# A change to a kernel

A Trainium2 kernel in raw Bass. Each change is traced through the code before it is run; then its result is given, and at the end why.

## The inputs

From the reference program:

~~~python
D_MODEL = 2048
BATCH = 1
SEQ = 256
DEPTH = 2
DEC_BATCH = 1
DEC_SEQ = 64
PAST_LEN = 256
CHUNK = 64
N_A = (DEPTH + 1) // 2
N_C = DEPTH // 2
EPS = 1e-6
RET_HEADS = 8
RET_DK = 128
RET_DV = 128
RET_WIDTH = RET_HEADS * RET_DV
POOL_WINDOWS = (2, 4, 8, 16)
POOL_GROUPS = 4
POOL_WIDTH = D_MODEL // 2
POOL_GROUP_DIM = POOL_WIDTH // POOL_GROUPS
POOL_BUF = max(POOL_WINDOWS) - 1
IN_A = 2 * RET_HEADS * RET_DK + 2 * RET_WIDTH + POOL_WIDTH
ML_HEADS = 8
ML_DK = 128
ML_DV = 256
ML_QK = ML_HEADS * ML_DK
ML_V = ML_HEADS * ML_DV
ML_CONV = 4
IN_C = 2 * ML_QK + 2 * ML_V + 2 * ML_HEADS
D_FF = 5632
FFN_CONV = 3
kernel_name = 'streaming_retention_pool_mlstm_convffn'
_drawn_inputs = setup_inputs
def setup_inputs(seed: int = 0) -> dict:
    key = jax.random.key(seed)
    ks = iter(jax.random.split(key, 40))
    nrm = lambda shape, scale: scale * jax.random.normal(next(ks), shape, jnp.float32)
    return {
        'x_prompt': nrm((BATCH, SEQ, D_MODEL), 1.0),
        'x_sample': nrm((DEC_BATCH, DEC_SEQ, D_MODEL), 1.0),
        'state_ret': nrm((N_A, DEC_BATCH, RET_HEADS, RET_DK, RET_DV), 0.3),
        'cache_pool': nrm((N_A, DEC_BATCH, POOL_BUF, POOL_WIDTH), 1.0),
        'state_mlstm_C': nrm((N_C, DEC_BATCH, ML_HEADS, ML_DK, ML_DV), 0.3),
        'state_mlstm_n': nrm((N_C, DEC_BATCH, ML_HEADS, ML_DK), 0.3),
        'state_mlstm_m': nrm((N_C, DEC_BATCH, ML_HEADS), 1.0),
        'cache_mlstm_conv': nrm((N_C, DEC_BATCH, ML_CONV - 1, 2 * ML_QK), 1.0),
        'cache_ffn_conv': nrm((DEPTH, DEC_BATCH, FFN_CONV - 1, D_FF), 1.0),
        'norm_mix': 1.0 + nrm((DEPTH, D_MODEL), 0.02),
        'norm_ffn': 1.0 + nrm((DEPTH, D_MODEL), 0.02),
        'norm_final': 1.0 + nrm((D_MODEL,), 0.02),
        'w_in_a': nrm((N_A, D_MODEL, IN_A), D_MODEL ** -0.5),
        'w_pool': nrm((N_A, POOL_GROUPS, POOL_GROUP_DIM, POOL_GROUP_DIM), POOL_GROUP_DIM ** -0.5),
        'pool_scale': 1.0 + nrm((N_A, POOL_WIDTH), 0.1),
        'w_out_a': nrm((N_A, RET_WIDTH + POOL_WIDTH, D_MODEL), (RET_WIDTH + POOL_WIDTH) ** -0.5),
        'w_in_c': nrm((N_C, D_MODEL, IN_C), D_MODEL ** -0.5),
        'conv_c_w': nrm((N_C, ML_CONV, 2 * ML_QK), 0.5),
        'conv_c_b': nrm((N_C, 2 * ML_QK), 0.01),
        'b_i': nrm((N_C, ML_HEADS), 0.1),
        'b_f': jnp.linspace(3.0, 6.0, ML_HEADS, dtype=jnp.float32)[None, :] + nrm((N_C, ML_HEADS), 0.1),
        'ml_norm': 1.0 + nrm((N_C, ML_V), 0.02),
        'w_out_c': nrm((N_C, ML_V, D_MODEL), ML_V ** -0.5),
        'w_up': nrm((DEPTH, D_MODEL, D_FF), D_MODEL ** -0.5),
        'w_gate': nrm((DEPTH, D_MODEL, D_FF), D_MODEL ** -0.5),
        'ffn_conv_w': nrm((DEPTH, FFN_CONV, D_FF), 0.6),
        'ffn_conv_b': nrm((DEPTH, D_FF), 0.01),
        'w_down': nrm((DEPTH, D_FF, D_MODEL), D_FF ** -0.5),
    }
def setup_inputs(seed=0):
    import zlib
    import numpy as np
    out = dict(_drawn_inputs(seed))
    spreads = {}
    factors = {'norm_final': 2.91, 'ml_norm': 7.11, 'ffn_conv_b': 7.157}
    for name, (base, spread) in spreads.items():
        noise = np.random.default_rng([zlib.crc32(name.encode()), seed]).standard_normal(out[name].shape)
        drawn = base * np.exp(spread * noise) if base else spread * noise
        out[name] = __import__('jax').numpy.asarray(drawn.astype(out[name].dtype))
    for name, factor in factors.items():
        out[name] = (out[name] * factor).astype(out[name].dtype)
    return out
~~~

## The kernel

This version passes the check below. Parts that the changes do not touch are left out, as marked.

~~~python
from contextlib import ExitStack, contextmanager
import numpy as np
import concourse.bass as bass
from concourse import mybir
F32 = mybir.dt.float32
F32R = mybir.dt.float32r
ALU = mybir.AluOpType
ACT = mybir.ActivationFunctionType
P = 128
D_MODEL, SEQ, DEC_SEQ, PAST_LEN = 2048, 256, 64, 256
T = SEQ + DEC_SEQ
HEADS, DK = 8, 128
RET_DV, ML_DV = 128, 256
POOL_WIDTH, POOL_GROUPS, POOL_BUF = 1024, 4, 15
ML_CONV, FFN_CONV = 4, 3
D_FF, EPS = 5632, 1e-6
KT = D_MODEL // P
FT = D_FF // P
BLOCKS = (16, 16, 12)
RING = 4
UK, UM = 4, 2
UW = UK * UM * P
WIDE_LO = 512 - T
# ... lines 24 to 26 left out
U_OUTA = U_POOL + POOL_GROUPS * 4
U_FFN0 = U_OUTA + KT // UM * 4
# ... lines 29 to 32 left out
U_OUTC = U_ML + GATE_UNITS + HEADS * 12
U_FFN1 = U_OUTC + KT // UM * 4
# ... lines 35 to 37 left out
PR_OUTA = PR_POOL + POOL_GROUPS
PR_FFN0 = PR_OUTA + KT // UM
FFN_PAIRS = FT + len(BLOCKS) * KT // UM
FFN_GROUPS = FFN_PAIRS // 2
PR_ML = PR_FFN0 + FFN_PAIRS
PR_OUTC = PR_ML + HEADS * 3
PR_FFN1 = PR_OUTC + KT // UM
# ... lines 45 to 47 left out
        self.at, self.width = {}, 0
    def add(self, name, width):
        self.at[name] = (self.width, width)
# ... lines 51 to 60 left out
CON = Layout()
# ... lines 62 to 65 left out
class Count:
    def __init__(self, sem):
        self.sem, self.base, self.n, self.i, self.per = sem, 0, 0, None, 0
    def inc(self, ins):
        ins.then_inc(self.sem, 1)
        self.n += 1
    def value(self):
        known = self.base + self.n
        return known if self.i is None else self.i * self.per + known
@contextmanager
def counted(engine, trips, per):
    for c, k in per:
        assert c.i is None
        c.base, c.n = c.base + c.n, 0
    with engine.Fori(0, trips) as i:
        for c, k in per:
            c.i, c.per = i, k
        yield i
    for c, k in per:
        assert c.n == k, (c.sem, c.n, k)
        c.base, c.n, c.i, c.per = c.base + k * trips, 0, None, 0
class Unit:
# ... lines 88 to 93 left out
    def number(self, add=0):
        return self.first + add if self.i is None else self.i * self.per + (self.first + add)
    def turn(self, scale, add):
        known = self.first // RING * scale + add
        return known if self.i is None else self.i * (self.per // RING * scale) + known
# ... lines 99 to 101 left out
def trunk_kernel(nc, x_in, weights, w_pool_in, cols_in, consts_in, ret_tables_in, ret_state_in, ml_state_in,
                 y_out, ret_out, pool_out, c_out, m_out, conv_out, ffn_out, m_scratch):
    with ExitStack() as ctx:
        def sb(name, width, dt=F32, parts=P):
            return ctx.enter_context(nc.sbuf_tensor(name, [parts, width], dt))
        def sem(name):
# ... lines 108 to 114 stand in the diff
        con = sb("con", CON.width)
        rt = sb("rt", T)
# ... lines 117 to 123 stand in the diff
        def piece(width, restart=False):
            if restart:
                used[0] = 0
            at = used[0]
            used[0] += width
            assert used[0] <= WORK, used
            return work[:, at:at + width]
        EXT = POOL_BUF + SEQ + POOL_BUF + DEC_SEQ
        SC = SEQ + P + DEC_SEQ
        w_pool = piece(2048, restart=True)
        sin_r = piece(T)
        ret_table, ret_s0 = piece(RET_TABLE), piece(RET_DV)
        heads_only = used[0]
        first_sq = work[:, heads_only + 6 * T:heads_only + 6 * T + 16 * T]
        q_t, k_pad, q_swap, k_swap, cos_r = (piece(w) for w in (T, 3 * P, T, T, T))
        v_pad, z_g, tanh_g, gate = (piece(w) for w in (3 * P, T, T, T))
        k_t, v_t = k_pad[:, 0:T], v_pad[:, 0:T]
        k_tok, v_tok = piece(3 * P), piece(3 * P)
        s_t = piece(SC)
        q_dec = piece(DEC_SEQ)
        s_new = piece(2 * RET_DV)
        o_sq, o_std, o_rs, mix = (piece(T) for _ in range(4))
        pool_ext = piece(2 * EXT)
        assert 5 * T >= 4 * EXT
        pool_a, pool_b = (work[:, heads_only + n * EXT:heads_only + (n + 2) * EXT] for n in (0, 2))
        pooled = piece(2 * T)
        pool_rows = piece(8 * 2 * POOL_BUF)
        QE = 3 + SEQ + 3 + DEC_SEQ
# ... lines 152 to 155 left out
        qk_ext = piece(2 * QE, restart=True)
        qk_pad, qk_tanh = piece(2 * QP), piece(2 * QW)
        qk = qk_pad.rearrange("p (m t) -> p m t", m=2)[:, :, 0:QW]
        conv_rows = piece(16 * 2 * 3)
        g_rows, g_pair, g_tok = piece(TP), piece(TP), piece(TP)
        num_sq, h_n, o_tanh = piece(3 * ML_DV), piece(3 * ML_DV), piece(2 * T)
        g_i, g_f, g_e, g_u, g_l, g_b = (v[:, n * T:(n + 1) * T] for v in (num_sq, h_n, o_tanh) for n in (0, 1))
        g_m = piece(8)
        m_b = piece(TP)
        late_x, dw = piece(4 * P), piece(4 * P)
        sm_t = dw
        iw_b, q_iw = piece(DEC_SEQ), piece(P)
        kw_tok = piece(TP)
        vm_pad, vm_tok = piece(2 * TP), piece(3 * VW)
        c_in, c_new = piece(VW), piece(2 * VW)
        o_z = piece(2 * T)
        floor_, floor_sq, m_std, m_rs = (piece(3) for _ in range(4))
        GE = 2 + SEQ + 2 + DEC_SEQ
        GW = GE - 2
# ... lines 175 to 181 stand in the diff
        def z_tile(t):
            return z.rearrange("p (h k t) -> p h k t", h=2, k=KT)[:, :, t, :]
        def two(ap, width=T):
            return ap.rearrange("p (m t) -> p m t", m=2)
        def tile(ap, t):
            return ap[:, bass.ds(t * T, T)]
        def tiles(ap, t):
            return ap[:, bass.ds(t * T, 2 * T)]
        def high(ap, t):
            return ap[:, bass.ds(t * 2 * T, T)]
        def low(ap, t):
            return ap[:, bass.ds(t * 2 * T + T, T)]
        def highs(ap, t):
            return two(ap[:, bass.ds(t * 2 * T, 4 * T)], 2 * T)[:, :, 0:T]
        def lows(ap, t):
            return two(ap[:, bass.ds(t * 2 * T, 4 * T)], 2 * T)[:, :, T:2 * T]
        def col(name, i=0, at=0):
            return cols[:, bass.ds(i + (COL[name] + at), 1)]
        ident, ones = con[:, CON["ident"]:CON["ident"] + P], con[:, CON["ones"]:CON["ones"] + P]
# ... lines 201 to 204 left out
        gb = ctx.enter_context(nc.psum_tensor("gb", [P, 4, 512], F32))
        ab = ctx.enter_context(nc.psum_tensor("ab", [P, 4, 512], F32))
        def bank(b, m):
            return gb[:, 2 * b + m, 0:T]
        def banks(b):
            return gb[:, 2 * b:2 * b + 2, 0:T]
        def lows_of(b):
            return gb[:, 2 * b:2 * b + 2, T:T + WIDE_LO]
        left_bank = ab[:, 1, :].rearrange("p (u c) -> p u c", u=2)
        def both(ap):
            return ap.unsqueeze(1).to_broadcast([P, 2, T])
        def sems(text):
            return [sem(name) for name in text.split()]
# ... lines 218 to 220 left out
        zeros_ready, first_a_hi, first_w_hi, first_a, first_w = sems(
            "zeros_ready first_a_hi first_w_hi first_a first_w")
        mix_loaded, cols_loaded, con_loaded, w_pool_loaded, ret_table_loaded, ret_s0_loaded, c_loaded = sems(
            "mix_loaded cols_loaded con_loaded w_pool_loaded ret_table_loaded ret_s0_loaded c_loaded")
        ret_stored, c_stored, y_stored, rows_stored = sems("ret_stored c_stored y_stored rows_stored")
        hi_ready, lo_ready, unit_used, pair_taken = sems("hi_ready lo_ready unit_used pair_taken")
        a_hi_ready, a_ready, sq_done, pool_step = sems("a_hi_ready a_ready sq_done pool_step")
        norm_sum, norm_std, rt_ready = sems("norm_sum norm_std rt_ready")
        first_squares, first_sum, last_added, last_squares, z_ready, rt_half = sems(
            "first_squares first_sum last_added last_squares z_ready rt_half")
        dve_step, = sems("dve_step")
        qk_raw, qk_ready, ret_intra, v_tok_ready, ret_state, mix_ready = sems(
            "qk_raw qk_ready ret_intra v_tok_ready ret_state mix_ready")
        ret_scores, v_turned, ret_summed, ret_sq_sum = sems("ret_scores v_turned ret_summed ret_sq_sum")
        gate_tanh, ret_sq, ret_std, mix_hi = sems("gate_tanh ret_sq ret_std mix_hi")
        b_ready, = sems("b_ready")
        pooled_ready, pool_summed, pool_hi = sems("pooled_ready pool_summed pool_hi")
        conv_ready, up_ready, f_ready, gelu_ready, up_hi = sems("conv_ready up_ready f_ready gelu_ready up_hi")
        gates_dve, gates_act, gates_turned, gates_tok = sems(
            "gates_dve gates_act gates_turned gates_tok")
        rows_in_dram, m_loaded = sems("rows_in_dram m_loaded")
        qk_conv, qk_tanh_ready, qk_silu, late_ready, iw_ready, dw_ready, ml_intra, vm_tok_ready = sems(
            "qk_conv qk_tanh_ready qk_silu late_ready iw_ready dw_ready ml_intra vm_tok_ready")
        ml_scores, vm_turned, ml_summed, num_sq_ready, ml_state, ml_var, ml_std, ml_rs = sems(
            "ml_scores vm_turned ml_summed num_sq_ready ml_state ml_var ml_std ml_rs")
# ... lines 246 to 253 stand in the diff
                down_unit, down_pair = unit0 + 4 * k, pair0 + k
                out.append((f, k, unit0, pair0, down_unit, down_pair))
                unit0, pair0, f = down_unit + KT // UM * (k // UK), down_pair + KT // UM, f + k
            return out
        block = ctx.enter_context(nc.Block())
        @block.sync
        def _(sp):
            def load(u):
                if u.i is not None or u.first >= RING:
                    sp.wait_ge(lo_ready, u.number(1 - RING))
                sp.dma_start(raw[:, u.slot * UW:(u.slot + 1) * UW],
                             weights[bass.ds(u.number(), 1)].rearrange("o p n -> p (o n)"))\
# ... lines 266 to 270 left out
            def head_row(array, h):
                return array[bass.ds(h, 1)].rearrange("o p n -> p (o n)")
# ... lines 273 to 275 left out
            for k in range(UK):
                part = slice(k * UM * P, (k + 1) * UM * P)
# ... lines 278 to 316 left out
            def load_m(h):
                sp.dma_start(m_b, m_scratch[bass.ds(h, 1)].to_broadcast([P, TP])).then_inc(m_loaded, 16)
# ... lines 319 to 342 left out
            sp.wait_ge(f_ready, FT)
# ... lines 344 to 352 left out
        def _(pool):
            step = Count(pool_step)
            def add_square(t, sem_, at):
                pool.wait_ge(pool_step, step.value())
                pool.wait_ge(sem_, at)
                pool.wait_ge(cols_loaded, 16)
                step.inc(nc.gpsimd.tensor_tensor(sq_one[:], tile(x, t), tile(x, t), ALU.mult))
                pool.wait_ge(pool_step, step.value())
                step.inc(nc.gpsimd.tensor_tensor(sq_sum[:], sq_sum[:], sq_one[:], ALU.add))
            def squares(norm, pair, pairs=KT // 2):
                if norm > 1:
                    pool.wait_ge(norm_sum, norm)
                step.inc(nc.gpsimd.memset(sq_sum[:], 0.0))
                with counted(pool, pairs, [(step, 4)]) as i:
                    for m in range(2):
                        add_square(i * 2 + m, pair_taken, i + (pair + 1))
                pool.wait_ge(pool_step, step.value())
# ... lines 370 to 375 left out
        def _(pe):
            def unit(u, kg, groups, act, b, taken=None, outs=UM):
                pe.wait_ge(lo_ready, u.number(1))
                if kg == 0 and taken is not None:
                    pe.wait_ge(pair_taken, taken)
                for m in range(outs):
                    for k in range(UK):
                        at = u.slot * UW + (k * outs + m) * P
                        hi, lo = high(act, kg * UK + k), low(act, kg * UK + k)
                        for n, (w, v) in enumerate(((w_hi, hi), (w_hi, lo), (w_lo, hi))):
                            last = nc.tensor.matmul(bank(b, m), w[:, at:at + P], v,
                                                    start=kg == k == n == 0,
                                                    stop=kg == groups - 1 and k == UK - 1 and n == 2)
                last.then_inc(unit_used, 1)
            def left_of(u, q, quads, act):
                for k in range(UK):
                    t = (q * UK + k) * 2 * T + T + WIDE_LO
                    w = w_hi[:, u.slot * UW:(u.slot + 2) * UW].rearrange("p (u k c) -> p u k c", u=2, k=UK)
# ... lines 394 to 403 stand in the diff
                if q == 0:
                    pe.wait_ge(left_saved, group)
                last = left_of(u, q, quads, act)
                if final:
                    last.then_inc(left_summed, 1)
                def high_weights(p):
                    if q == 0:
                        pe.wait_ge(pair_taken, taken + p)
                    for m in range(UM):
                        for k in range(UK):
                            at, t = u.plus(p).slot * UW + (k * UM + m) * P, (q * UK + k) * 2 * T
                            nc.tensor.matmul(gb[:, 2 * p + m, :], w_hi[:, at:at + P], act[:, t:t + 512],
                                             start=q == k == 0, stop=False)
                def low_weights(p):
                    pe.wait_ge(lo_ready, u.number(p + 1))
                    for m in range(UM):
                        for k in range(UK):
                            at, t = u.plus(p).slot * UW + (k * UM + m) * P, (q * UK + k) * 2 * T
                            last = nc.tensor.matmul(bank(p, m), w_lo[:, at:at + P], act[:, t:t + T],
                                                    start=False, stop=final and k == UK - 1)
                    last.then_inc(unit_used, 1)
# ... lines 425 to 441 stand in the diff
                return nc.tensor.matmul(out, lhs, rhs, start=start, stop=stop)
            def first_norm():
                pe.wait_ge(con_loaded, 16)
                pe.wait_ge(first_sum, 1)
                small(ab[:, 0, 0:T], ones, first_sq[:, 0:T]).then_inc(norm_sum, 1)
            def norm(k):
                pe.wait_ge(sq_done, k)
                small(ab[:, 0, 0:T], ones, sq_sum[:]).then_inc(norm_sum, 1)
            def turn(out, src, width, parts=P):
                return nc.tensor.transpose(out, src, ident[0:parts, 0:parts])
# ... lines 452 to 505 left out
            def first_unit():
                for k in range(UK):
# ... lines 508 to 515 left out
                    for m in range(UM):
                        at, hi, lo = (k * UM + m) * P, high(a, k), low(a, k)
# ... lines 518 to 552 left out
            def out_pairs(unit0, pair0, after_step, before_step):
                for kg in range(4):
                    before_step(kg)
                    unit(Unit(unit0 + kg), kg, 4, b, 0, pair0 - 1)
                    after_step(kg)
                for kg in range(4):
                    unit(Unit(unit0 + 4 + kg), kg, 4, b, 1, pair0)
                with pe.Fori(0, KT // UM // 2 - 1) as i:
                    for p in range(2):
                        for kg in range(4):
                            unit(Unit(unit0 + 8 + 4 * p + kg, i, 8), kg, 4, b, p, i * 2 + (pair0 + 1 + p))
            def after_a(kg):
                if kg == 1:
                    pool_product(3)
            def before_a(kg):
# ... lines 568 to 574 stand in the diff
                        for q in range(4):
                            pe.wait_ge(a_ready, a_base + 2 * q + 2)
                            wide_quad(Unit(u0 + 2 * q), q, 4, a, p0 - 1, group)
                            if q == 1:
                                norm(k_norm)
                        done = 1
                    with pe.Fori(0, k // 2 - done) as i:
                        for q in range(4):
                            wide_quad(Unit(u0 + 8 * done + 2 * q, i, 8), q, 4, a, i * 2 + (p0 + 2 * done - 1),
                                      i + (group + done))
                    group += k // 2
                    quads = k // UK
                    for q in range(quads):
                        pe.wait_ge(f_ready, f_base + f // 2 + 2 * q + 2)
                        wide_quad(Unit(down_u + 2 * q), q, quads, b, down_p - 1, group)
                    if quads == 4:
                        with pe.Fori(0, 3) as i:
                            for q in range(4):
                                wide_quad(Unit(down_u + 8 + 2 * q, i, 8), q, 4, b, i * 2 + (down_p + 1), i + (group + 1))
                    else:
                        for g in range(1, 4):
                            for q in range(quads):
                                wide_quad(Unit(down_u + 2 * (quads * g + q)), q, quads, b, down_p + 2 * g - 1,
                                          group + g, last and g == 3)
                    group += 4
            ffn(U_FFN0, PR_FFN0, 1, 8, 0, 0)
# ... lines 601 to 706 left out
        def _(act):
            def split(u):
# ... lines 709 to 714 left out
                nc.scalar.activation(w_hi[:, at:at + UW], raw[:, at:at + UW], ACT.Copy).then_inc(hi_ready, 1)
            def a_upper(p, weight, sem_, at):
                act.wait_ge(sem_, at)
                act.wait_ge(mix_loaded if weight == "mix0" else cols_loaded, 16)
# ... lines 719 to 737 left out
            def ret_mix(h):
                act.wait_ge(mix_ready, h + 1)
                act.wait_ge(cols_loaded, 16)
                nc.scalar.activation(high(b, h), mix, ACT.Copy).then_inc(mix_hi, 1)
# ... lines 742 to 805 left out
            def out_pairs(unit0, pair0, weight, extra):
                for kg in range(4):
                    split(Unit(unit0 + AHEAD + kg))
                    extra(kg)
                with act.Fori(0, KT // UM - 1) as i:
                    for kg in range(4):
                        split(Unit(unit0 + AHEAD + 4 + kg, i, 4))
                        if kg == 1:
                            a_upper(i, weight, pair_taken, i + (pair0 + 1))
# ... lines 815 to 817 left out
            out_pairs(U_OUTA, PR_OUTA, "ffn0", extra_a)
# ... lines 819 to 821 left out
            def ffn_upper(g, t):
                act.wait_ge(up_ready, g + 1)
                act.wait_ge(cols_loaded, 16)
                nc.scalar.activation(highs(b, t), two(up), ACT.Copy).then_inc(up_hi, 1)
            def z_of(p):
                for m in range(2):
                    last = nc.scalar.activation(z_tile(p * 2 + m), two(tile(x, p * 2 + m), HALF), ACT.Copy,
                                                scale=col("final", p * 2, m))
# ... lines 830 to 836 stand in the diff
                    for j in range(8):
                        split(Unit(u0 + AHEAD + j))
                        if j == 1 and n == 0:
                            a_upper(KT // UM - 1, weight, pair_taken, p0)
                        if j == 3 and n == 0:
                            norm(k_norm)
                        if j == 6:
                            save_left(group)
                    with act.Fori(0, k // 2 - 1) as i:
                        for j in range(8):
# ... lines 847 to 851 left out
                            if j == 6:
                                save_left(i + (group + 1))
                    group += k // 2
                    quads = k // UK
                    final = n == len(BLOCKS) - 1
                    for j in range(2 * quads):
# ... lines 858 to 862 left out
                        if j == 2 * quads - 2:
                            save_left(group)
                    if quads == 4:
                        assert not final
                        with act.Fori(0, 3) as i:
                            for j in range(8):
                                split(Unit(down_u + AHEAD + 8 + j, i, 8))
                                if j == 6:
                                    save_left(i + (group + 1))
# ... lines 872 to 887 left out
                else:
                    act.wait_ge(pair_taken, down_p + KT // UM - 1)
# ... lines 890 to 908 left out
            def qk_tanh_of(h):
                act.wait_ge(qk_conv, h + 1)
                nc.scalar.activation(two(qk_tanh, QW), qk, ACT.Tanh, scale=0.5).then_inc(qk_tanh_ready, 1)
# ... lines 912 to 989 left out
            z_of(KT // UM - 1)
            norm(4)
        @block.vector
        def _(dve):
            step = Count(dve_step)
            V = nc.vector
            def own():
                dve.wait_ge(dve_step, step.value())
            def split(u):
# ... lines 999 to 1002 left out
                if u.i is None and U_GATES <= u.first < U_GATES + GATE_UNITS:
# ... lines 1004 to 1008 left out
            def a_lower(p, weight, ready):
                dve.wait_ge(a_hi_ready, ready)
                for m in range(2):
                    t = p * 2 + m
                    last = V.scalar_tensor_tensor(low(a, t), tile(x, t), col(weight, p * 2, m),
                                                  high(a, t).bitcast(F32), ALU.mult, ALU.subtract)
                last.then_inc(a_ready, 1)
            def norm(k):
                dve.wait_ge(norm_std, k + 1)
                V.reciprocal(rt[:], std[:]).then_inc(rt_ready, 1)
# ... lines 1019 to 1025 stand in the diff
                V.tensor_tensor(two(tiles(x, p * 2))[:, :, 0:WIDE_LO], lows_of(b),
                                two(tiles(x, p * 2))[:, :, 0:WIDE_LO], ALU.add).then_inc(pair_taken, 1)
                dve.wait_ge(pair_taken, taken)
            def add_to_x(p, b, units, taken):
                used(units)
                V.tensor_tensor(two(tiles(x, p * 2)), banks(b), two(tiles(x, p * 2)), ALU.add)\
                    .then_inc(pair_taken, 1)
                dve.wait_ge(pair_taken, taken)
            half = slice(0, P // 2), slice(P // 2, P)
            def ret_rotated(h, units, cos, sin):
                used(units)
                for dst, swap, m in ((q_t, q_swap, 0), (k_t, k_swap, 1)):
                    V.tensor_tensor(dst, bank(0, m), cos, ALU.mult)
# ... lines 1039 to 1051 left out
            def first_qk_scaled():
                dve.wait_ge(qk_raw, 1)
                V.tensor_tensor(q_t, q_t, rt[:], ALU.mult)
                V.tensor_tensor(k_t, k_t, rt[:], ALU.mult).then_inc(qk_ready, 1)
# ... lines 1056 to 1067 left out
            def ret_tail(h, j, stored=True):
                if j == 0:
                    used(h * 8 + 8)
                    V.tensor_tensor(v_t, bank(1, 0), rt[:], ALU.mult)
                    V.tensor_tensor(z_g, bank(1, 1), rt[:], ALU.mult).then_inc(pair_taken, 1)
# ... lines 1073 to 1098 left out
            def pool_steps(j, units):
# ... lines 1100 to 1104 left out
                ext, dst, other = two(pool_ext, EXT), two(pool_a, EXT), two(pool_b, EXT)
                s0 = POOL_BUF + SEQ + POOL_BUF
                src = banks(b)
# ... lines 1108 to 1119 left out
                src, width = ext, EXT
                for level in range(j + 1):
# ... lines 1122 to 1126 left out
                    src, dst, other = dst, other, dst
# ... lines 1128 to 1135 left out
                V.scalar_tensor_tensor(two(pooled)[:, :, SEQ:T], src[:, :, d0:d0 + DEC_SEQ], 1.0 / w,
                                       ext[:, :, s0:EXT], ALU.mult, ALU.subtract).then_inc(pooled_ready, 1)
# ... lines 1138 to 1143 left out
            def first_part(k):
# ... lines 1145 to 1154 left out
                at = slice(k * UM * P, (k + 1) * UM * P)
# ... lines 1156 to 1172 left out
            step.inc(V.tensor_tensor(first_sq[:, 0:w], first_sq[:, 0:w], first_sq[:, w:2 * w], ALU.add))
            own()
# ... lines 1175 to 1177 left out
            for w in (4 * T, 2 * T):
                step.inc(V.tensor_tensor(first_sq[:, 0:w], first_sq[:, 0:w], first_sq[:, w:2 * w], ALU.add))
                own()
            V.tensor_tensor(first_sq[:, 0:T], first_sq[:, 0:T], first_sq[:, T:2 * T], ALU.add).then_inc(first_sum, 1)
            split(Unit(10))
            for j in range(8):
                split(Unit(8 + AHEAD + j))
                if j == 0:
# ... lines 1186 to 1192 stand in the diff
                if j == 1:
                    ret_tail(0, 0)
                if j == 2:
                    ret_weigh(0)
                if j == 3:
                    ret_tail(0, 2)
                if j == 4:
                    ret_tail(0, 3, stored=False)
                if j == 5:
                    own()
# ... lines 1203 to 1208 left out
            with counted(dve, HEADS - 2, [(step, 2)]) as i:
# ... lines 1210 to 1223 left out
            def out_pairs(unit0, pair0, weight, a_base, before, extra):
                for kg in range(4):
                    before(kg)
                    split(Unit(unit0 + AHEAD + kg))
                    extra(kg)
                with dve.Fori(0, 3) as i:
                    for p in range(2):
                        for kg in range(4):
                            split(Unit(unit0 + AHEAD + 4 + 4 * p + kg, i, 8))
                            if kg == 0:
                                add_to_x(i * 2 + p, p, i * 8 + (unit0 + 4 + 4 * p), i * 2 + (pair0 + 1 + p))
                            if kg == 2:
                                a_lower(i * 2 + p, weight, i * 2 + (a_base + 1 + p))
                for kg in range(4):
                    split(Unit(unit0 + AHEAD + 28 + kg))
                    if kg == 0:
                        add_to_x(6, 0, unit0 + 28, pair0 + 7)
                    if kg == 2:
                        a_lower(6, weight, a_base + 7)
# ... lines 1243 to 1245 left out
                if kg == 2:
                    pool_lower(3)
            out_pairs(U_OUTA, PR_OUTA, "ffn0", 8, lambda kg: None, extra_a)
            def ffn_gate(layer, t, units, taken):
                ext = two(g_ext, GE)
                s0 = 2 + SEQ + 2
# ... lines 1252 to 1267 stand in the diff
                rows = ffn_rows[:, bass.ds(t * 4 + layer * FT * 4, 8)].rearrange("p (m g t) -> p m g t", m=2, g=2)
                for n in range(FFN_CONV):
                    for m in range(2):
                        w = col(f"ffn_w{layer}", t * 3, m * FFN_CONV + n)
                        if n == 0:
                            ins = V.tensor_scalar(conv[:, m, :], ext[:, m, 0:GW], w, col(f"ffn_b{layer}", t, m),
                                                  ALU.mult, ALU.add)
                        else:
                            if m == 0:
                                own()
                            ins = V.scalar_tensor_tensor(conv[:, m, :], ext[:, m, n:n + GW], w, conv[:, m, :],
                                                         ALU.mult, ALU.add)
                    if n < FFN_CONV - 1:
                        step.inc(ins)
                        src = ext[:, :, SEQ:SEQ + 2] if n == 0 else ext[:, :, GE - 2:GE]
                        V.tensor_scalar(rows[:, :, n, :], src, 1.0, None, ALU.mult)
                ins.then_inc(conv_ready, 1)
            def ffn_up(g, units, taken):
# ... lines 1286 to 1296 stand in the diff
                act_ = two(g_act, GW)
                V.tensor_tensor(two(up)[:, :, 0:SEQ], two(up)[:, :, 0:SEQ], act_[:, :, 0:SEQ], ALU.mult)
                V.tensor_tensor(two(up)[:, :, SEQ:T], two(up)[:, :, SEQ:T], act_[:, :, SEQ + 2:GW], ALU.mult)\
                    .then_inc(up_ready, 1)
# ... lines 1301 to 1307 stand in the diff
                    for j in range(8):
                        if j == 0 and n == 0:
                            add_to_x(KT // UM - 1, 1, u0, p0)
                        elif j == 0:
# ... lines 1312 to 1317 stand in the diff
                        if j == 3 and n == 0:
                            norm(k_norm)
                    with counted(dve, k // 2 - 1, [(step, 3)]) as i:
                        for j in range(8):
                            if j == 0:
                                ffn_up(i + g, i * 8 + (u0 + 8), i * 2 + (p0 + 2))
                            if j == 7:
# ... lines 1325 to 1338 stand in the diff
                            add_wide_to_x(0, 0, down_u + 2 * quads - 1, down_p + 1)
                        if j == 3:
                            ffn_lower(g + k // 2 - 1, k - 2)
                        split(Unit(down_u + AHEAD + j))
                        if j == 0:
                            ffn_conv(layer, f + k - 2, g + k // 2 - 1)
# ... lines 1345 to 1360 stand in the diff
                                    add_wide_to_x(2 * m, 0, down_u + 2 * quads * (m + 1) - 1, down_p + 2 * m + 1)
# ... lines 1362 to 1368 stand in the diff
            def gates(j):
                if j == 0:
                    used(U_GATES + GATE_UNITS)
                    V.tensor_tensor(g_i[H8, :], ab[H8, 1, 0:T], rt[H8, :], ALU.mult)
                    V.tensor_tensor(g_u[H8, :], ab[64:64 + HEADS, 1, 0:T], rt[64:64 + HEADS, :], ALU.mult)
                    V.tensor_tensor(g_f[H8, :], ab[32:32 + HEADS, 1, 0:T], rt[32:32 + HEADS, :], ALU.mult)
                    step.inc(V.tensor_tensor(g_l[H8, :], ab[96:96 + HEADS, 1, 0:T], rt[96:96 + HEADS, :], ALU.mult))
                    own()
                    V.scalar_tensor_tensor(g_i[H8, :], g_i[H8, :], cols[H8, COL["b_i"]:COL["b_i"] + 1], g_u[H8, :],
                                           ALU.add, ALU.add)
                    step.inc(V.scalar_tensor_tensor(g_f[H8, :], g_f[H8, :], cols[H8, COL["b_f"]:COL["b_f"] + 1],
                                                    g_l[H8, :], ALU.add, ALU.add))
                    own()
                    V.scalar_tensor_tensor(g_e[H8, :], g_f[H8, :], -1.0, g_f[H8, :], ALU.mult, ALU.max)\
                        .then_inc(gates_dve, 1)
                if j == 1:
# ... lines 1385 to 1388 left out
                    step.inc(V.reciprocal(g_e[H8, :], g_b[H8, :]))
                    own()
                    step.inc(V.tensor_tensor(g_u[H8, :], g_u[H8, :], g_e[H8, :], ALU.mult))
                if j == 2:
                    dve.wait_ge(gates_act, 2)
                    own()
                    step.inc(V.tensor_tensor(g_l[H8, :], g_l[H8, :], g_u[H8, :], ALU.subtract))
                    own()
                    step.inc(V.scalar_tensor_tensor(g_f[H8, :], g_f[H8, :], 0.0, g_l[H8, :], ALU.min,
                                                    ALU.subtract))
                    own()
# ... lines 1400 to 1419 left out
            def ml_qk(h, units, b):
                used(units)
                ext, z = two(qk_ext, QE), qk
                s0 = 3 + SEQ + 3
# ... lines 1424 to 1430 left out
                for n in range(ML_CONV):
                    for m in range(2):
# ... lines 1433 to 1436 left out
                        else:
                            if m == 0:
                                own()
                            ins = V.scalar_tensor_tensor(z[:, m, :], ext[:, m, n:n + QW], w, z[:, m, :],
# ... lines 1441 to 1443 left out
                    if n < 2:
                        src = ext[:, :, SEQ:SEQ + 3] if n == 0 else ext[:, :, QE - 3:QE]
                        V.tensor_scalar(rows[:, :, n, :], src, 1.0, None, ALU.mult)
                ins.then_inc(qk_conv, 1)
            def ml_silu(h):
                dve.wait_ge(qk_conv, h + 1)
                dve.wait_ge(qk_tanh_ready, h + 1)
                V.scalar_tensor_tensor(qk, two(qk_tanh, QW), 1.0, qk, ALU.add, ALU.mult).then_inc(qk_silu, 1)
# ... lines 1452 to 1468 left out
            def ml_v(h, units, b):
                used(units)
                V.tensor_tensor(two(vm_pad, TP)[:, :, 0:T], banks(b), both(rt[:]), ALU.mult).then_inc(pair_taken, 1)
# ... lines 1472 to 1503 left out
            def ml_o(h, units, b):
                used(units)
                V.tensor_tensor(two(o_z), banks(b), both(rt[:]), ALU.mult).then_inc(pair_taken, 1)
# ... lines 1507 to 1588 left out
            with counted(dve, HEADS // 2 - 1, [(step, 16)]) as i:
# ... lines 1590 to 1593 left out
                        if j == 0:
                            ml_o(i * 2 + (1 + d), first, 1 - d)
                        ml_tail(i * 2 + (1 + d), j)
                        ml_steps(i * 2 + (2 + d), j, first, d)
            def extra_c(kg):
                if kg == 0:
# ... lines 1600 to 1606 stand in the diff
            own()
            for m in range(2):
                t = x[:, (KT - 2 + m) * T:(KT - 2 + m) * T + WIDE_LO]
                V.tensor_tensor(t, lows_of(1)[:, m, :], t, ALU.add).then_inc(last_added, 1)
            dve.wait_ge(norm_std, 5)
            dve.wait_ge(z_ready, KT // UM)
            for tokens in range(2):
                at = slice(tokens * HALF, (tokens + 1) * HALF)
                V.reciprocal(rt[:, at], std[:, at]).then_inc(rt_half, 1)
                dve.wait_ge(rt_half, tokens + 1)
                for half in range(2):
                    y = y_piece(z, 2 * tokens + half).rearrange("p (k t) -> p k t", k=KT // 2)
                    V.tensor_tensor(y, y, rt[:, at].unsqueeze(1).to_broadcast([P, KT // 2, HALF]), ALU.mult)\
                        .then_inc(y_ready, 1)
    return nc
def shape_constants():
# ... lines 1623 to 1629 left out
        at, width = CON.at[name]
# ... lines 1631 to 1635 left out
    put("ident", np.eye(P))
# ... lines 1637 to 1655 left out
def kernel(**inputs):
# ... lines 1657 to 1681 left out
    for layer, at in ((0, U_FFN0), (1, U_FFN1)):
        f = 0
        for k in BLOCKS:
            rows = slice(f * P, (f + k) * P)
            gate, up = (units_of(a[n][layer][:, rows]).reshape(k // 2, 4, P, UW) for n in ("w_gate", "w_up"))
# ... lines 1687 to 1704 left out
        at, width = COL.at[name]
        cols[0:rows, at:at + width] = v.reshape(rows, width)
    for layer in range(2):
# ... lines 1708 to 1742 left out
    ffn = got["out_ffn"].reshape(P, 2, FT, 2, 2)
# ... lines 1744 to 1753 left out
~~~

## The check

Each version is built for the chip and then run in the instruction-level simulator with its race detector on. The run must end, and the outputs must be finite and agree with the reference within bounds. A version can fail by a data race, a semaphore race, a deadlock, NaN or inf, wrong values, a read of memory that it has not written, or a refusal by the build. The simulator fills memory that was never written with NaN and refuses most reads of bytes that still belong to an earlier tile.

## Change 1, to the kernel above

~~~diff
--- before.py
+++ after.py
@@ -108,7 +108,6 @@
             return ctx.enter_context(nc.semaphore(name))
         x = sb("x", KT * T)
         a, b = sb("a", KT * 2 * T, F32R), sb("b", KT * 2 * T, F32R)
-        left, ident_r = sb("left", 4 * P, F32R), sb("ident_r", P, F32R)
         raw = sb("raw", RING * UW)
         w_hi, w_lo = sb("w_hi", RING * UW, F32R), sb("w_lo", RING * UW, F32R)
         cols = sb("cols", COL.width)
@@ -117,7 +116,7 @@
         sq_sum, sq_one = sb("sq_sum", T), sb("sq_one", T)
         std = sb("std", T)
         ffn_rows = sb("ffn_rows", 2 * FT * 4)
-        WORK = 10600
+        WORK = 11240
         work = sb("work", WORK)
         used = [0]
         HALF = T // 2
@@ -175,7 +174,8 @@
         g_ext = piece(2 * GE, restart=True)
         g_conv, g_act = piece(2 * GW), piece(2 * GW)
         up = piece(2 * T)
-        low_part = piece(2 * WIDE_LO)
+        low_part = piece(2 * T)
+        left, left_t = piece(4 * P), piece(4 * P)
         sq_last, z = piece(2 * T), piece(KT * T)
         def y_piece(ap, g):
             return ap[:, g * KT // 2 * HALF:(g + 1) * KT // 2 * HALF]
@@ -246,8 +246,8 @@
         h_ready, h_turned, o_tanh_ready, ml_y, ml_y_hi, ml_b_ready = sems(
             "h_ready h_turned o_tanh_ready ml_y ml_y_hi ml_b_ready")
         y_ready, = sems("y_ready")
-        gate_scaled, ident_ready, left_summed, left_saved = sems(
-            "gate_scaled ident_ready left_summed left_saved")
+        gate_scaled, left_summed, left_saved, left_turned = sems(
+            "gate_scaled left_summed left_saved left_turned")
         def ffn_blocks(unit0, pair0):
             out, f = [], 0
             for k in BLOCKS:
@@ -394,10 +394,6 @@
                     last = nc.tensor.matmul(left_bank, act[:, t:t + P], w[:, :, k, :], start=q == k == 0,
                                             stop=q == quads - 1 and k == UK - 1)
                 return last
-            def turn_left(p):
-                for m in range(UM):
-                    nc.tensor.matmul(gb[:, 2 * p + m, WIDE_LO:T], left[:, (2 * p + m) * P:(2 * p + m + 1) * P],
-                                     ident_r[:], start=False, stop=False)
             def wide_quad(u, q, quads, act, taken, group, apart=False):
                 final = q == quads - 1
                 pe.wait_ge(hi_ready, u.number(2))
@@ -425,17 +421,10 @@
                 if apart and final:
                     for p in range(2):
                         high_weights(p)
-                        if p == 0:
-                            pe.wait_ge(left_saved, group + 1)
-                        turn_left(p)
                         low_weights(p)
                     return
                 for p in range(2):
                     high_weights(p)
-                if final:
-                    pe.wait_ge(left_saved, group + 1)
-                    for p in range(2):
-                        turn_left(p)
                 for p in range(2):
                     low_weights(p)
             def small(out, lhs, rhs, start=True, stop=True):
@@ -568,7 +557,6 @@
                 pe.wait_ge(b_ready, 4 * kg + 4)
             out_pairs(U_OUTA, PR_OUTA, after_a, before_a)
             def ffn(unit0, pair0, k_norm, a_base, f_base, group, last=False):
-                pe.wait_ge(ident_ready, 1)
                 for n, (f, k, u0, p0, down_u, down_p) in enumerate(ffn_blocks(unit0, pair0)):
                     done = 0
                     if n == 0:
@@ -830,7 +818,8 @@
                 last.then_inc(z_ready, 1)
             def save_left(group):
                 act.wait_ge(left_summed, group + 1)
-                nc.scalar.activation(left[:], ab[:, 1, :], ACT.Copy).then_inc(left_saved, 1)
+                act.wait_ge(left_turned, group)
+                nc.scalar.activation(left, ab[:, 1, :], ACT.Copy).then_inc(left_saved, 1)
             def ffn(unit0, pair0, k_norm, g0, weight, next_weight, group):
                 for n, (f, k, u0, p0, down_u, down_p) in enumerate(ffn_blocks(unit0, pair0)):
                     g = g0 + f // 2
@@ -1019,7 +1008,21 @@
                 dve.wait_ge(rt_ready, k + 1)
             def used(u_last):
                 dve.wait_ge(unit_used, u_last)
+            def turn_left(group, p=None):
+                dve.wait_ge(left_saved, group + 1)
+                own()
+                src, dst = (v.rearrange("p (m b t) -> p m b t", m=4, b=4) for v in (left, left_t))
+                for tokens in range(4):
+                    for feats in range(4):
+                        last = V.transpose(dst[feats * 32:(feats + 1) * 32, :, tokens, :],
+                                           src[tokens * 32:(tokens + 1) * 32, :, feats, :])
+                last.then_inc(left_turned, 1)
+                dve.wait_ge(left_turned, group + 1)
+                if p is not None:
+                    at = x[:, bass.ds(p * 2 * T, 4 * T)].rearrange("p (m t) -> p m t", m=4)[:, :, WIDE_LO:T]
+                    step.inc(V.tensor_tensor(at, at, left_t.rearrange("p (m t) -> p m t", m=4), ALU.add))
             def add_wide_to_x(p, b, units, taken):
+                own()
                 used(units)
                 step.inc(V.tensor_tensor(two(tiles(x, p * 2)), banks(b), two(tiles(x, p * 2)), ALU.add))
                 own()
@@ -1186,7 +1189,6 @@
                     norm(0)
                     V.memset(two(pool_ext, EXT)[:, :, 0:POOL_BUF], 0.0)
                     V.memset(v_pad[:, T:3 * P], 0.0)
-                    V.tensor_copy(ident_r[:], ident).then_inc(ident_ready, 1)
                     first_qk_scaled()
                     V.tensor_tensor(cos_r, con[:, CON["cos"]:CON["cos"] + T], rt[:], ALU.mult)
                     step.inc(V.tensor_tensor(sin_r, con[:, CON["sin"]:CON["sin"] + T], rt[:], ALU.mult))
@@ -1252,16 +1254,17 @@
                 V.tensor_scalar(ext[:, :, 2 + SEQ:s0],
                                 cols[:, bass.ds(t * 2 + COL[f"ffn_hist{layer}"], 4)]
                                 .rearrange("p (m t) -> p m t", m=2), 1.0, None, ALU.mult)
+                r, lo = both(rt[:]), two(low_part)
+                own()
+                V.tensor_tensor(lo[:, :, WIDE_LO:T], two(left_t[:, 0:2 * P], P), r[:, :, WIDE_LO:T], ALU.mult)
                 used(units)
-                r = both(rt[:])
-                own()
-                V.tensor_tensor(two(low_part, WIDE_LO), lows_of(0), r[:, :, 0:WIDE_LO], ALU.mult)
+                V.tensor_tensor(lo[:, :, 0:WIDE_LO], lows_of(0), r[:, :, 0:WIDE_LO], ALU.mult)
                 V.tensor_tensor(ext[:, :, 2:2 + SEQ], banks(0)[:, :, 0:SEQ], r[:, :, 0:SEQ], ALU.mult)
                 V.tensor_tensor(ext[:, :, s0:GE], banks(0)[:, :, SEQ:T], r[:, :, SEQ:T], ALU.mult)\
                     .then_inc(pair_taken, 1)
                 dve.wait_ge(pair_taken, taken)
-                V.tensor_tensor(ext[:, :, 2:2 + WIDE_LO], ext[:, :, 2:2 + WIDE_LO], two(low_part, WIDE_LO), ALU.add)\
-                    .then_inc(gate_scaled, 1)
+                V.tensor_tensor(ext[:, :, 2:2 + SEQ], ext[:, :, 2:2 + SEQ], lo[:, :, 0:SEQ], ALU.add)
+                V.tensor_tensor(ext[:, :, s0:GE], ext[:, :, s0:GE], lo[:, :, SEQ:T], ALU.add).then_inc(gate_scaled, 1)
             def ffn_conv(layer, t, g):
                 dve.wait_ge(gate_scaled, g + 1)
                 ext, conv = two(g_ext, GE), two(g_conv, GW)
@@ -1286,11 +1289,12 @@
                 used(units)
                 dve.wait_ge(gate_scaled, g + 1)
                 r = both(rt[:])
-                V.tensor_tensor(two(low_part, WIDE_LO), lows_of(1), r[:, :, 0:WIDE_LO], ALU.mult)
+                lo = two(low_part)
+                V.tensor_tensor(lo[:, :, 0:WIDE_LO], lows_of(1), r[:, :, 0:WIDE_LO], ALU.mult)
+                V.tensor_tensor(lo[:, :, WIDE_LO:T], two(left_t[:, 2 * P:4 * P], P), r[:, :, WIDE_LO:T], ALU.mult)
                 V.tensor_tensor(two(up), banks(1), r, ALU.mult).then_inc(pair_taken, 1)
                 dve.wait_ge(pair_taken, taken)
-                step.inc(V.tensor_tensor(two(up)[:, :, 0:WIDE_LO], two(up)[:, :, 0:WIDE_LO], two(low_part, WIDE_LO),
-                                         ALU.add))
+                step.inc(V.tensor_tensor(up, up, low_part, ALU.add))
             def ffn_product(g):
                 dve.wait_ge(gelu_ready, g + 1)
                 own()
@@ -1301,7 +1305,7 @@
             def ffn_lower(g, t):
                 dve.wait_ge(up_hi, g + 1)
                 V.tensor_tensor(lows(b, t), two(up), highs(b, t).bitcast(F32), ALU.subtract).then_inc(f_ready, 1)
-            def ffn(layer, unit0, pair0, k_norm, g0, weight, next_weight, a_base):
+            def ffn(layer, unit0, pair0, k_norm, g0, weight, next_weight, a_base, group):
                 V.memset(two(g_ext, GE)[:, :, 0:2], 0.0)
                 for n, (f, k, u0, p0, down_u, down_p) in enumerate(ffn_blocks(unit0, pair0)):
                     g = g0 + f // 2
@@ -1312,6 +1316,8 @@
                             add_wide_to_x(KT // UM - 1, 1, u0, p0)
                         if j == 7:
                             ffn_gate(layer, f, u0 + 7, p0 + 1)
+                        if j == 6:
+                            turn_left(group)
                         split(Unit(u0 + AHEAD + j))
                         if j == 2 and n == 0:
                             a_lower(KT // UM - 1, weight, a_base)
@@ -1325,14 +1331,18 @@
                                 ffn_gate(layer, i * 2 + (f + 2), i * 8 + (u0 + 15), i * 2 + (p0 + 3))
                             if j == 3:
                                 ffn_lower(i + g, i * 2)
+                            if j == 6:
+                                turn_left(i + (group + 1))
                             split(Unit(u0 + AHEAD + 8 + j, i, 8))
                             if j == 0:
                                 ffn_conv(layer, i * 2 + f, i + g)
                             if j == 1:
                                 ffn_product(i + g)
+                    group += k // 2
                     quads = k // UK
-                    final = n == len(BLOCKS) - 1
                     for j in range(2 * quads):
+                        if j == 2 * quads - 2:
+                            turn_left(group, 0)
                         if j == 0:
                             ffn_up(g + k // 2 - 1, down_u, down_p)
                         if j == 2 * quads - 1:
@@ -1345,16 +1355,20 @@
                         if j == 1:
                             ffn_product(g + k // 2 - 1)
                     if quads == 4:
-                        with counted(dve, 3, [(step, 2)]) as i:
+                        with counted(dve, 3, [(step, 3)]) as i:
                             for j in range(8):
                                 if j == 0:
                                     add_wide_to_x(i * 2 + 1, 1, i * 8 + (down_u + 8), i * 2 + (down_p + 2))
                                 if j == 7:
                                     add_wide_to_x(i * 2 + 2, 0, i * 8 + (down_u + 15), i * 2 + (down_p + 3))
+                                if j == 6:
+                                    turn_left(i + (group + 1), i * 2 + 2)
                                 split(Unit(down_u + AHEAD + 8 + j, i, 8))
                     else:
                         for m in range(1, 4):
                             for j in range(2 * quads):
+                                if j == 2 * quads - 2:
+                                    turn_left(group + m, 2 * m)
                                 if j == 0:
                                     add_wide_to_x(2 * m - 1, 1, down_u + 2 * quads * m, down_p + 2 * m)
                                 if j == 2 * quads - 1:
@@ -1362,7 +1376,8 @@
                                 split(Unit(down_u + AHEAD + 2 * quads * m + j))
                                 if j in (2, 3) and next_weight:
                                     a_lower(2 * m - 4 + j, next_weight, a_base + 2 * m - 3 + j)
-            ffn(0, U_FFN0, PR_FFN0, 1, 0, "ffn0", "mix1", 16)
+                    group += 4
+            ffn(0, U_FFN0, PR_FFN0, 1, 0, "ffn0", "mix1", 16, 0)
             H8 = slice(0, HEADS)
             C_S = 0.25 * DK ** -0.5
             ends = slice(SEQ - 1, T, DEC_SEQ)
@@ -1600,7 +1615,7 @@
                     ml_o(HEADS - 1, U_OUTC, 1)
                 ml_tail(HEADS - 1, kg)
             out_pairs(U_OUTC, PR_OUTC, "ffn1", 24, lambda kg: None, extra_c)
-            ffn(1, U_FFN1, PR_FFN1, 3, FT // 2, "ffn1", None, 32)
+            ffn(1, U_FFN1, PR_FFN1, 3, FT // 2, "ffn1", None, 32, FFN_GROUPS)
             used(UNITS)
             for m in range(2):
                 step.inc(V.tensor_tensor(tile(x, KT - 2 + m), bank(1, m), tile(x, KT - 2 + m), ALU.add))
~~~

### Trace

1. The diff, hunk by hunk.
 - `left`, `ident_r` leave their own SBUF tensors; `WORK` goes 10600 to 11240.
 - `low_part` grows to 2*T; `left`, `left_t` become work pieces, which shifts `sq_last` and `z`.
 - Semaphore `ident_ready` goes, `left_turned` comes.
 - PE: `turn_left`, both its waits on `left_saved` at `group + 1`, and the `ident_ready` wait go.
 - ACT: `save_left` also waits `left_turned`.
 - DVE: `turn_left` does sixteen block transposes, optionally adding into x; `add_wide_to_x` gains `own()`.
 - DVE: the `ident_r` copy goes; `ffn_gate` and `ffn_up` scale `left_t`.
 - DVE `ffn` takes `group`, calls `turn_left`; the down loop counts 3 steps.

2. Space. Removed 4*128+128 = 640 columns, added 640 to `work`: the total is unchanged. FFN pieces, with GE = 324 and GW = 322: g_ext 0..648, g_conv and g_act to 1936, up to 2576, low_part to 3216, left to 3728, left_t to 4240, sq_last to 4880, z to 10000. The assert on WORK holds.

3. Is the transpose the right one? `left_bank` is [128 tokens, u, 256], so `left` is four 128-feature blocks, and WIDE_LO = 192 leaves tokens 192..319. For tokens=1, feats=2, source partitions 32..63, columns m*128+64..95, go to partitions 64..95, columns m*128+32..63. That is the transposed place. VectorE transposes 32x32 blocks SBUF to SBUF by the Trainium skill's VectorE page; it does not state dtypes, so fp32 remains a small doubt. Each transpose has a single input, so the rule on two SBUF inputs in different quadrants does not apply.

4. Arithmetic. u=0 is the gate, `left_t[:, 0:2 * P]`; u=1 is up, `left_t[:, 2 * P:4 * P]`. `low_part` then holds 192 + 128 = 320 tokens, and ext takes 0:SEQ and SEQ:T of it. In the down part `turn_left(group, 0)` adds to tiles 0..3, then p = 2, 4, 6 reach tiles 4..15, each before the matching `add_wide_to_x`. Each tile gets the part once.

5. Does the count hold? Down loop: one step in each of two `add_wide_to_x`, one in `turn_left(…, i * 2 + 2)`: 3. Gate loop: `ffn_up` 1 and `ffn_conv` 2; `turn_left` without p adds none. Groups per layer: 8+4+8+4+6+4 = 34 = FFN_GROUPS (68/2), so layer 1 starts at 34.

6. Could the handshake deadlock? `split(Unit(10))` followed by `8 + AHEAD + j` indicates AHEAD = 3. At j=6 of the first group DVE has split through u0+8; PE needs lo_ready through u0+6 before q=3, and `left_of` needs hi_ready u0+8. ACT splits u0+9 needing u0+5 used, which q=2 gives. So left_summed, left_saved and left_turned follow in turn. With three quads, turn_left sits at j=4, after `ffn_lower` at j=3, so the f_ready that the last quad awaits is already given. No cycle appears.

7. Reuse of left, left_t, low_part. ACT overwrites `left` only after `left_turned` reaches group. `own()` in `turn_left` stands after the step of the last reader of `left_t`: `ffn_up`, or after a down group the previous `turn_left`'s addition into x. `ffn_gate` has `own()` before writing lo, and `ffn_up` waits gate_scaled. These close.

8. The removed PE waits. The next group's q=0 still waits `left_saved, group`, so bank ab[:,1] is guarded inside one ffn. After the last group of layer 0 no PE wait on left_saved 34 is printed before the mLSTM gates, which use ab bank 1 (`ab[H8, 1, 0:T]`). With AHEAD = 3, DVE splits unit down_u+24 at j=3 of the last group, before `turn_left` at j=4. If that unit is the first gate unit, its lo_ready does not imply save_left has read the bank. The gate unit's place and its waits are left out, so this is a possible second fault only.

9. Do the moved pieces meet older users of `work`? In layer 0, ACT writes `left` after PE's waits on a_ready, which DVE gives after its retention work; stores from s_new lie at least 2496 + 4288 columns up, beyond 4240. In layer 0 that closes.

10. Now z, moved up. Before, z ran 3600..8720 (sq_last from 2960); now it runs 4880..10000. Which mLSTM pieces lie at 8720..10000? The widths QP, TP, VW are left out, but bounds follow. Taking QP = 323, TP = 320 and VW = 256 as minima: 652 + 646 + 646 + 96 + 960 + 1536 + 640 + 8 + 320 + 1024 + 192 + 320 + 640 + 768 + 256 = 8704 is the least start of `c_new`. After `c_new` come o_z 640 and four pieces of 3, and the old WORK was 10600, so `c_new` ends by 9948. Hence `c_new` lies wholly inside the new z, in its second half 7440..10000. With the minima only, the old z could touch 16 columns of it; padded widths (TP a multiple of 128, VW carrying an n column) put `c_new` near 9284, clear of the old z.

11. Who reads `c_new` late? It is the new state in two slots of VW, matched by `c_stored`, so it is stored by DMA. Two slots may mean that writing head h needs only the store of head h-2, leaving heads 6 and 7 without a wait in the head loop. Then `z_of` on ACT writes `z_tile(p * 2 + m)`: at 7440 + 160*t, tiles from about 11 onward cover `c_new`. The printed waits near it are on pair_taken, which DVE and PE chains give. Nothing in the diff adds a wait on `c_stored`, and the passing layout had no need of one before z.

12. Could queue order serve instead? The Trainium skill's DMA page says completion is not FIFO per issuing engine: only the full increment means that all data landed. That does not settle whether the weight loads and f_ready order the store's read against ACT's write. Where `c_stored` is awaited is left out; a wait at the kernel's end would be too late for z.

13. Weighing. Values, counts and handshake look right. The foremost risk is the `z` write over `c_new` against the last state stores, unordered in the printed lines; next the ab bank 1 reuse at the start of the mLSTM part. Both are races. The forecast is a data race, with a pass possible if hidden waits cover both.

Verdict before the run: it fails with a data race (chance of passing: 36 in 100).

### Result

The version passed the check.

## Why change 1 passed

A near version failed with a data race:

~~~text
RaceCondition: Single-core race (core 0)
READ(x) without proper synchronization with prior op WRITE(x) which is DVE instruction #814, but this READ is only synchronized with DVE instructions through #813.
Prior Instruction I-11187 : DVE TensorTensor wait:S[left_turned]>=9 out=[dt.float32@x_set+192:[[5120, 128], [320, 4], [1, 128]]] in=[dt.float32@x_set+192:[[5120, 128], [320, 4], [1, 128]], dt.float32@work_set+3728:[[11240, 128], [1, 512]]] op=AluOpType.add  update:S[dve_step]++1
[cut]
~~~

From that version to this one:

~~~diff
--- before.py
+++ after.py
@@ -1023,4 +1023,5 @@
                     step.inc(V.tensor_tensor(at, at, left_t.rearrange("p (m t) -> p m t", m=4), ALU.add))
             def add_wide_to_x(p, b, units, taken):
+                own()
                 used(units)
                 step.inc(V.tensor_tensor(two(tiles(x, p * 2)), banks(b), two(tiles(x, p * 2)), ALU.add))
~~~

The weak spot is the new in-place addition to `x` on the Vector queue. In the down part, `turn_left(group, 0)` ends with `step.inc(V.tensor_tensor(at, at, left_t…, ALU.add))` on tokens 192..319 of tiles 0..3. The next turn of the loop runs `add_wide_to_x(0, 0, …)`, which reads and rewrites tiles 0 and 1 whole. Its `used(units)` waits for PE only. The added `own()` waits for `dve_step` at `step.value()`, which counts that addition.

The near version lacks only this line. Its message names the writer: `x_set+192`, four tiles at stride 320, `work_set+3728` (`left_t`), after `left_turned>=9`, the value for group 8, the first down group. The reader, cut from the message, is likely the first addition in `add_wide_to_x`. "Only through #813" fits `dve.wait_ge(left_turned, group + 1)`, which covers the last transpose but not the addition #814.

The rule comes from the message and the Trainium skill's VectorE page: the DRAIN does not make a same-engine read after write safe. The earlier kernel needed no such wait, since PE's `turn_left` added this part in PSUM.

Values hold too: tiles 0..3, 4..7, 8..11 and 12..15 each receive their part once.

On a chip. No chip run of this version is shown, and a pass in the simulator leaves that open.

The trace in hindsight. Steps 11 and 13 went wrong. Step 11 says heads 6 and 7 are left "without a wait in the head loop" and from that makes an unordered `z` write over `c_new`. The overlap found in step 10 follows from the printed widths and the least values of the others, but the two-slot wait scheme was assumed. "Nothing in the diff adds a wait" shows only that the diff adds none; the run reports no such race. "Near 9284" rests on unprinted widths.

The possible fault of step 8, ab bank 1 at the start of the mLSTM part, was not reported in the passing version either; which line orders it is not printed.

The deciding place was named in step 1 ("`add_wide_to_x` gains `own()`") and never tested. Step 4 says the additions come "each before the matching `add_wide_to_x`", which is issue order only, and step 7 checks the `own()` in `turn_left` for `left_t` alone. Reading `used(units)` beside `step.inc(V.tensor_tensor(at, at, …` would have shown that `own()` is the line that closes the riskiest access.

To carry over. When an accumulation moves from PSUM to an in-place Vector addition, check that a wait for a count that includes that addition, or an explicit drain, stands before the next Vector instruction on those bytes; a wait on PE such as `used(units)` here, or on an earlier Vector instruction, does not cover it.
